# A change to a kernel

A Trainium2 kernel in Tile. Each change is traced through the code before it is run; then its result is given, and at the end why.

## The inputs

From the reference program:

~~~python
D_MODEL = 2048
BATCH = 1
SEQ = 256
DEPTH = 2
CHUNK = 64
Q_BLOCK = 128
N_MIXERS = 2
CONV_WIDTH = 31
N_HEADS = 16
QK_NOPE_DIM = 128
QK_ROPE_DIM = 64
V_HEAD_DIM = 128
Q_LORA_RANK = 512
KV_LORA_RANK = 512
D_FF = 4 * D_MODEL
ROPE_THETA = 10000.0
NORM_EPS = 1e-6
LN_EPS = 1e-5
N_CONV_LAYERS = (DEPTH + 1) // 2
N_MLA_LAYERS = DEPTH // 2
kernel_name = "hybrid_conformer_conv_mla_sqrelu_trunk"
_drawn_inputs = setup_inputs
def setup_inputs(seed: int = 0) -> dict:
    key = jax.random.key(seed)
    ks = iter(jax.random.split(key, 32))
    f32 = jnp.float32
    def dense(shape, fan_in):
        return jax.random.normal(next(ks), shape, f32) * (fan_in ** -0.5)
    def gain(shape):
        return 1.0 + 0.02 * jax.random.normal(next(ks), shape, f32)
    def bias(shape):
        return 0.02 * jax.random.normal(next(ks), shape, f32)
    Nc, Nm, D = N_CONV_LAYERS, N_MLA_LAYERS, D_MODEL
    x = jax.random.normal(next(ks), (BATCH, SEQ, D), f32)
    positions = jnp.broadcast_to(jnp.arange(SEQ, dtype=jnp.int32)[None, :], (BATCH, SEQ))
    return {
        "x": x,
        "positions": positions,
        "norm_mixer_g": gain((DEPTH, D)),
        "norm_mlp_g": gain((DEPTH, D)),
        "conv_w_pw1": dense((Nc, D, 2 * D), D),
        "conv_b_pw1": bias((Nc, 2 * D)),
        "conv_w_dw": dense((Nc, CONV_WIDTH, D), CONV_WIDTH),
        "conv_b_dw": bias((Nc, D)),
        "conv_ln_g": gain((Nc, D)),
        "conv_ln_b": bias((Nc, D)),
        "conv_w_pw2": dense((Nc, D, D), D),
        "conv_b_pw2": bias((Nc, D)),
        "mla_w_in": dense((Nm, D, Q_LORA_RANK + KV_LORA_RANK + QK_ROPE_DIM), D),
        "mla_q_norm_g": gain((Nm, Q_LORA_RANK)),
        "mla_kv_norm_g": gain((Nm, KV_LORA_RANK)),
        "mla_w_q_up": dense((Nm, Q_LORA_RANK, N_HEADS * (QK_NOPE_DIM + QK_ROPE_DIM)), Q_LORA_RANK),
        "mla_w_kv_up": dense((Nm, KV_LORA_RANK, N_HEADS * (QK_NOPE_DIM + V_HEAD_DIM)), KV_LORA_RANK),
        "mla_w_o": dense((Nm, N_HEADS * V_HEAD_DIM, D), N_HEADS * V_HEAD_DIM),
        "mlp_w1": dense((DEPTH, D, D_FF), D),
        "mlp_w2": dense((DEPTH, D_FF, D), D_FF),
        "final_norm_g": gain((D,)),
    }
def setup_inputs(seed=0):
    import zlib
    import numpy as np
    out = dict(_drawn_inputs(seed))
    spreads = {}
    factors = {'norm_mixer_g': 4.019,
     'conv_b_pw1': 4.105,
     'conv_ln_g': 3.94,
     'conv_ln_b': 4.626,
     'conv_b_pw2': 2.671,
     'mla_q_norm_g': 8.0,
     'mla_kv_norm_g': 8.0,
     'final_norm_g': 2.905}
    for name, (base, spread) in spreads.items():
        noise = np.random.default_rng([zlib.crc32(name.encode()), seed]).standard_normal(out[name].shape)
        drawn = base * np.exp(spread * noise) if base else spread * noise
        out[name] = __import__('jax').numpy.asarray(drawn.astype(out[name].dtype))
    for name, factor in factors.items():
        out[name] = (out[name] * factor).astype(out[name].dtype)
    return out
~~~

## The kernel

This version passes the check below. Parts that the changes do not touch are left out, as marked.

~~~python
import math
from contextlib import ExitStack
from fractions import Fraction
import concourse.bass as bass
import concourse.tile as tile
from concourse import mybir
from concourse._compat import with_exitstack
from concourse.masks import make_identity
F32 = mybir.dt.float32
F32R = mybir.dt.float32r
BF16 = mybir.dt.bfloat16
I32 = mybir.dt.int32
AF = mybir.ActivationFunctionType
ALU = mybir.AluOpType
AX = mybir.AxisListType
P = 128
D = 2048
KC = D // P
T = 2
S = T * P
FF = 4 * D
NB = 512
NNB = D // NB
W = 31
PAD = W - 1
H = 16
DN = 128
DR = 64
DV = 128
QR = 512
# ... lines 31 to 39 stand in the diff
WB = 6
LOOK = WB // 2 - 1
LAST_PE = 22
SIDE = 2
LAST_SIDE = (3, 6, 4)
JOIN = 14
LEAD = 7
REST = (16, 18, 22)
LAST_REST = (20, 17, 0)
FILL_AT = (5, 15)
ORDERS = "STSTSTOSTSTSTSTT", "TSTSTSTOSTSTSTST"
N_S, N_G = 9, 2
SEVENS = tuple(((0, 1, 3, 4, 5, 6, 7),) * 3 + (last,) for last in ((0, 2, 4), (0, 2)))
MADE = tuple((range(8),) * 3 + (last,) for last in ((0, 2, 1, 3, 4, 5, 6, 7),) * 2)
LATE_G = ((3, 5, 6, 7), (3, 4, 5, 6, 7))
N_WARM = 14
N_WARM_LN = (8, 26, 14)
EPS = 1e-6
LN_EPS = 1e-5
SCALE = (DN + DR) ** -0.5
NEG = -1.0e30
TWO_PI = 2.0 * math.pi
def two_pi_parts(n, bits=6):
    rest = Fraction("6.283185307179586476925286766559005768394338798750")
    parts, lsb = [], Fraction(1, 8)
# ... lines 65 to 72 left out
def trunk_kernel(
    ctx: ExitStack,
# ... lines 75 to 81 left out
    conv_w_dw: bass.AP,
    conv_b_dw: bass.AP,
    conv_ln_g: bass.AP,
    conv_ln_b: bass.AP,
    conv_w_pw2: bass.AP,
    conv_b_pw2: bass.AP,
    mla_w_in: bass.AP,
    mla_q_norm_g: bass.AP,
    mla_kv_norm_g: bass.AP,
    mla_w_q_up: bass.AP,
    mla_w_kv_up: bass.AP,
    mla_w_o: bass.AP,
    mlp_w1: bass.AP,
    mlp_w2: bass.AP,
    final_norm_g: bass.AP,
    inv_freq: bass.AP,
    out: bass.AP,
):
    nc = tc.nc
    PSUM = bass.MemoryType.PSUM
# ... lines 102 to 108 stand in the diff
        psum_cx[0] = ExitStack()
        psum.clear()
        for kind, n in banks.items():
# ... lines 112 to 118 stand in the diff
    uid = [0]
    def nm(s):
        uid[0] += 1
        return f"{s}_{uid[0]}"
    def acc_tile():
        return psum["acc"].tile([P, NB], F32, tag="acc", name=nm("acc"))
    def tr_tile():
        return psum["tr"].tile([P, NB], F32, tag="tr", name=nm("tr")) if "tr" in psum else acc_tile()
    def load(srcs, nj, pool=None):
        shape = [P, nj, sum(src.shape[-1] for src in srcs)]
        if pool is None:
            raw = wpool.tile(shape, F32, tag="raw", name=nm("raw"), bufs=3)
        else:
            raw = pool.tile(shape, F32, tag="more", name=nm("raw"), bufs=1)
        at = 0
        for src in srcs:
            nc.sync.dma_start(raw[:, :, at : at + src.shape[-1]], src)
            at += src.shape[-1]
        return raw
    def split_half(raw, h, eng):
        _, nj, cols = raw.shape
        js = slice(h * nj // 2, (h + 1) * nj // 2)
        hi = wpool.tile([P, nj // 2, cols], F32R, tag="hi", name=nm("hi"), bufs=WB)
        lo = wpool.tile([P, nj // 2, cols], F32R, tag="lo", name=nm("lo"), bufs=WB)
        nc.scalar.activation(hi, raw[:, js, :], AF.Copy)
        eng.tensor_tensor(lo, raw[:, js, :], hi.bitcast(F32), op=ALU.subtract)
        return hi, lo
    def split(raw, eng):
        half = raw.shape[1] // 2
        parts = [split_half(raw, h, eng) for h in range(2)]
        def at_j(j):
            hi, lo = parts[j // half]
            return hi[:, j % half, :], lo[:, j % half, :]
        return at_j
    def load_split(srcs, nj):
        return split(load(srcs, nj), nc.vector)
    def rows(w, k0, nk, c0, n):
        return w[k0 * P : (k0 + nk) * P, c0 : c0 + n].rearrange(
            "(j p) n -> p j n", p=P
        )
    def mm3(ps, sh, sl, mh, ml, start, stop):
        nc.tensor.matmul(ps, sh, mh, start=start, stop=False)
        nc.tensor.matmul(ps, sl, mh, start=False, stop=False)
        nc.tensor.matmul(ps, sh, ml, start=False, stop=stop)
    def hi_part(ps, hi, scale=1.0):
        nc.scalar.activation(hi, ps, AF.Copy, scale=scale)
    def lo_part(ps, hi, lo, scale=None):
        if scale is None:
            nc.vector.tensor_tensor(lo, ps, hi.bitcast(F32), op=ALU.subtract)
        else:
            nc.vector.scalar_tensor_tensor(
                out=lo, in0=ps, scalar=scale, in1=hi.bitcast(F32), op0=ALU.mult, op1=ALU.subtract
# ... lines 171 to 177 stand in the diff
        nc.vector.reciprocal(y, t)
        nc.vector.scalar_tensor_tensor(out=t, in0=y, scalar=-0.5, in1=y, op0=ALU.mult, op1=ALU.mult)
        nc.vector.tensor_tensor(t, t, v, op=ALU.mult)
        nc.vector.scalar_tensor_tensor(out=y, in0=t, scalar=1.5, in1=y, op0=ALU.add, op1=ALU.mult)
        return y
    def warm(fn):
        w = small.tile([P, 1], F32, tag="warm", name=nm("warm"))
        nc.scalar.activation(w, ident[:, 0:1], fn)
    def keep_warm(src, n):
        pt = acc_tile()
        for i in range(n):
            nc.tensor.transpose(pt[:, i % 4 * P : (i % 4 + 1) * P], src, ident)
    def rms_rstd(ssq, n_parts, dim, name):
        ms = small.tile([P, T], F32, tag=f"ms{name}", name=nm("ms"))
        if n_parts > 1:
            nc.vector.tensor_reduce(ms, ssq, axis=AX.X, op=ALU.add)
            nc.vector.tensor_scalar(ms, ms, scalar1=1.0 / dim, scalar2=None, op0=ALU.mult)
        else:
            nc.vector.tensor_scalar(ms, ssq[:, :, 0], scalar1=1.0 / dim, scalar2=None, op0=ALU.mult)
        return rsqrt(ms, T, EPS, name)
    def to_T(src, k0, hi, lo, gain, pt=None):
        pt = pt if pt is not None else tr_tile()
        for j in range(2):
            for t in range(T):
                nc.tensor.transpose(
                    pt[:, j * S + t * P : j * S + (t + 1) * P],
# ... lines 204 to 206 left out
        ps = [pt[:, j * S : (j + 1) * S] for j in range(2)]
        for j in range(2):
            hi_part(ps[j], hi(k0 + j), gain[:, k0 + j : k0 + j + 1])
        for j in range(2):
            lo_part(ps[j], hi(k0 + j), lo(k0 + j), gain[:, k0 + j : k0 + j + 1])
    repool("c", acc=4, tr=1, sum=3)
    xs = main.tile([P, T, D], F32, name="xs")
    for h in range(2):
        for t in range(T):
            (nc.sync, nc.scalar)[t].dma_start(
                xs[:, t, h * (D // 2) : (h + 1) * (D // 2)],
                x[0, t * P : (t + 1) * P, h * (D // 2) : (h + 1) * (D // 2)],
            )
    vec_rows = [(norm_mixer_g, 2 * KC), (norm_mlp_g, 2 * KC), (conv_b_pw1, 2 * KC), (conv_b_dw, KC)]
    vec_rows2 = [(conv_ln_g, KC), (conv_ln_b, KC), (mla_q_norm_g, QR // P), (mla_kv_norm_g, KR // P)]
    ident = const.tile([P, P], F32, name="ident")
    make_identity(nc, ident)
    def stage_rows(pool, srcs, queue):
        stage = pool.tile([P, P], F32, tag="stage", name=nm("stage"), bufs=6)
        at = 0
        for v, r in srcs:
# ... lines 228 to 245 stand in the diff
        xt_cx[0] = ExitStack()
        return xt_cx[0].enter_context(tc.tile_pool(name=name, bufs=bufs, side="right", reuse_waits="tile"))
    ctx.callback(lambda: xt_cx[0].close())
    def open_xt(name):
        pool = right_pool(name, 1)
        xt[:] = [
            pool.tile([P, KC // NNB, 2 * S], F32R, name=nm("xt")) for _ in range(NNB)
        ]
    xhl = lambda k: xt[k // 4][:, k % 4, :]
    xh = lambda k: xhl(k)[:, :S]
    xl = lambda k: xhl(k)[:, S:]
    open_xt("xt0")
    spare = []
# ... lines 259 to 265 stand in the diff
                nc.vector.tensor_tensor(xs[:, t, sl], ps[t], xs[:, t, sl], op=ALU.add)
            else:
                nc.vector.scalar_tensor_tensor(
                    out=xs[:, t, sl], in0=ps[t], scalar=r_scale[:, t : t + 1], in1=xs[:, t, sl],
                    op0=ALU.mult, op1=ALU.add,
                )
        def prepare(n, only=None):
            sl = slice(n * NB, (n + 1) * NB)
            if last:
                if gain is not None:
                    for j in range(2):
                        to_T(xs, 4 * n + 2 * j, xh, xl, gain)
                for t in range(T) if only is None else [only]:
                    nc.scalar.activation(spare[-1](), xs[:, t, sl], AF.Square, accum_out=ssq[:, t, n : n + 1])
        return ssq, add, prepare
    def product_A(w, k_lo, nk, hi, lo, add, prepare, blocks=range(NNB), due=(), finish=None, before=None):
        due = list(due)
        for n in blocks:
            ps = [acc_tile() for _ in range(T)]
            n_end = 3 if finish is not None and n == blocks[-1] else 0
            wjs = []
            def products(u, t):
                for j in range(4):
                    k = 4 * u + j
                    mm3(ps[t], hi(k, t), lo(k, t), *wjs[u](j), k == 0, k == nk - 1)
            for u in range(nk // 4):
                wjs.append(load_split([rows(w, k_lo + 4 * u, 4, n * NB, NB)], 4))
                if u < nk // 4 - n_end:
                    for j in range(4):
                        k = 4 * u + j
                        for t in range(T):
                            mm3(ps[t], hi(k, t), lo(k, t), *wjs[u](j), k == 0, k == nk - 1)
                while due:
                    prepare(due.pop(0))
                if u == 0 and n_end:
                    before()
            if n_end:
                for t in range(T):
                    for u in range(nk // 4 - n_end, nk // 4):
                        products(u, t)
                    add(n, ps, t)
                    prepare(n, t)
                    finish(t)
            else:
                for t in range(T):
                    add(n, ps, t)
                due.append(n)
        while due:
            prepare(due.pop(0))
    NPAIR = FF // P // PARTS // 2
    A11, A22, A12, S3, S1, S2, S4 = range(7)
    class Unit:
        def __init__(self, src, nj, chunks):
            self.src, self.nj, self.chunks = src, nj, chunks
# ... lines 320 to 327 stand in the diff
    def stream(chunks, todo, blocked, pool):
        units = list(dict.fromkeys(unit for unit, _ in chunks))
        raws, parts, homes = {}, {}, {}
        def start(home):
            if len(raws) < len(units):
                unit = units[len(raws)]
                homes[unit] = home
                raws[unit] = load([unit.src], unit.nj, home)
        done = [0]
        def next_step():
            if todo and (todo[0] not in blocked or blocked[todo[0]]()):
                todo.pop(0)()
        def prep():
            n = done[0]
            if n == len(chunks):
                return
            done[0] += 1
            unit, c = chunks[n]
            unit.chunks[c].prep(raws[unit], parts.setdefault(unit, {}))
            if done[0] < len(chunks):
# ... lines 348 to 351 left out
            if c == unit.last_read:
                start(homes[unit])
        for home in (None, None, None, pool):
            start(home)
        for n, (unit, c) in enumerate(chunks):
            chunk = unit.chunks[c]
            while done[0] < min(n + WB, len(chunks)):
                for _ in range(2 if len(todo) > 4 else 1):
                    next_step()
                prep()
            if done[0] == len(chunks):
                for fn in todo[: 2 if n < len(chunks) - 1 else None]:
                    todo.remove(fn)
                    fn()
            chunk.run(parts[unit])
            if chunk.now is not None:
                chunk.now()
            todo += chunk.after
        while todo:
# ... lines 371 to 377 stand in the diff
        def f_tile():
            return first_tiles.pop("f", None) or mp.tile([P, 8, P], F32, tag="W", name=nm("W"), bufs=1)
        def up_units(hs, q, p, extra):
            sevens = SEVENS[layer][q]
            held = {}
            large = p in sevens or (q == PARTS - 1 and p in LATE_G[layer])
            def up_unit(b):
# ... lines 385 to 391 stand in the diff
                            ps.append(acc_tile())
                        wh, wl = parts.pop(h)
                        for low in (h, 1 - h):
                            for j in range(8):
                                k = 8 * h + j
                                if low:
                                    nc.tensor.matmul(ps[0][:, :S], wl[:, j, :], xh(k), start=False, stop=False)
                                else:
                                    nc.tensor.matmul(ps[0], wh[:, j, :], xhl(k), start=k == 0, stop=k == KC - 1)
                    def out():
                        if b == 0:
                            held["u"] = u_tile()
                        nc.scalar.activation(held["u"][:, b, :], ps[0], AF.Copy)
                    if h == 0:
                        return Chunk(prep, run)
                    return Chunk(prep, run, [add, lambda: None, square, forms, part] + extra if b == 1 else [], now=out)
                unit = Unit(rows(w1, 0, KC, ((q * NPAIR + p) * 2 + b) * P, P), KC, [chunk(h) for h in range(2)])
                unit.last_read = 1
                return unit
# ... lines 411 to 413 left out
            def square():
# ... lines 415 to 417 left out
                if p in sevens:
                    held["f"] = f = f_tile()
                    nc.scalar.activation(f[:, 0:4, :].rearrange("p (b t) n -> p b (t n)", b=2), v, AF.Square)
                    held["src"], shape, tag, n = f[:, 1:8, :], [P, 7, P], "s", N_S
                else:
                    nc.scalar.activation(v, v, AF.Square)
                    held["src"], shape = v, [P, 2, S]
                    tag, n = ("s", N_S) if large else ("g", N_G)
                held["hl"] = [mp.tile(shape, F32R, tag=tag + c, name=nm(tag + c), bufs=n) for c in "hl"]
# ... lines 427 to 440 left out
        def down_units(hs, q, n2, held, final):
# ... lines 442 to 444 left out
            last = q == PARTS - 1
            if last and not made_stage:
                made_stage.append(residual_stage(True, next_gain, r2))
            nssq, _, prepare = made_stage[0] if last else (None, None, None)
# ... lines 449 to 452 left out
            tail = last and n2 == NNB // 2 - 1 and finish is not None
            kept, kept_uv = [], []
            def xs_add(n, src, t):
                sl = slice(n * NB, (n + 1) * NB)
                nc.vector.scalar_tensor_tensor(
                    out=xs[:, t, sl], in0=src, scalar=r2[:, t : t + 1], in1=xs[:, t, sl], op0=ALU.mult, op1=ALU.add
# ... lines 459 to 464 left out
            def plain(p, k, part, n, t):
                gh, gl = (a[:, k, t * P : (t + 1) * P] for a in hs[p])
                bs = n - na
                mm(outs[t, n], gh, gl, part[0][:, bs, :], part[1][:, bs, :], (last or (t, n) == (0, na)) and p == last_plain and k == 1)
# ... lines 469 to 484 left out
            def end():
                if not last:
# ... lines 487 to 506 left out
            def plain_unit(p):
                def chunk(k):
                    def prep(raw, parts):
                        parts[k] = hi_lo(2)
# ... lines 511 to 521 left out
                    if p == NPAIR - 2 and last and n2 == NNB // 2 - 1:
# ... lines 523 to 527 left out
            def seven_unit(p):
# ... lines 529 to 531 left out
                def run(names):
                    def fn(parts):
                        for name, f, key, i in names:
                            part = parts[key]
                            mm(name, *gh_gl(f), part[0][:, i, :], part[1][:, i, :],
                               closing and (not last or name in ("P1", "Q5", "Q6", "Q7")))
                    return fn
                def close_one():
                    sums_left.append(n2)
                    kept_uv.append(mp.tile([P, 2, NB], F32, tag="W", name=nm("W"), bufs=1))
# ... lines 542 to 545 left out
                def close_four():
                    while todo and last:
                        todo.pop(0)()
                    first, *others = early()
                    if not last:
# ... lines 551 to 554 left out
                def sums(raw):
                    x.append(raw.rearrange("p j (b n) -> p (j b) n", b=2))
                    tt.extend(mp.tile([P, 2, NB], F32, tag=c, name=nm(c), bufs=1) for c in ("T", "V"))
                    nc.vector.tensor_tensor(
                        tt[0], x[0][:, 0:1, :].broadcast_to([P, 2, NB]), x[0][:, 1:3, :], op=ALU.add
                    )
                def one(raw, parts):
                    parts["one"] = hi_lo(1)
                    split_into(parts["one"], x[0][:, 1:2, :])
                    nc.vector.tensor_tensor(tt[1][:, 0, :], tt[0][:, 0, :], x[0][:, 2, :], op=ALU.add)
                def two(raw, parts):
                    parts["two"] = hi_lo(2)
                    split_into(parts["two"], x[0][:, 2:4, :])
                    nc.vector.tensor_tensor(tt[1][:, 1, :], tt[1][:, 0, :], x[0][:, 3, :], op=ALU.add)
                def t13(raw, parts):
                    parts["t13"] = hi_lo(2)
                    split_into(parts["t13"], tt[0])
                def t24(raw, parts):
                    parts["t24"] = hi_lo(2)
                    split_into(parts["t24"], tt[1])
                return [
                    Chunk(one, run([("P1", A11, "one", 0)]), now=close_one if closing else None, ahead=sums),
                    Chunk(
                        two, run([("Q3", S4, "two", 0), ("P2", A12, "two", 1)]),
                        now=close_two if closing and not last else None,
                    ),
                    Chunk(t13, run([("Q5", S1, "t13", 0), ("Q7", S3, "t13", 1)])),
                    Chunk(
                        t24, run([("Q6", S2, "t24", 0), ("P4", A22, "t24", 1)]),
                        now=(close_four if closing else leave if not last and n2 == q % 2 else None),
# ... lines 585 to 587 left out
            for p in range(NPAIR):
                chunks, last_read = seven_unit(p) if p in sevens else plain_unit(p)
                unit = Unit(rows(w2, 2 * (q * NPAIR + p), 2, na * NB, 2 * NB), 2, chunks)
# ... lines 591 to 593 left out
        with ExitStack() as cx:
            mp = cx.enter_context(tc.tile_pool(name=f"mp{layer}", bufs=1, reuse_waits="tile"))
            todo, chunks = [], []
            spare.append(lambda: mp.tile([P, 2, NB], F32, tag="W", name=nm("W"), bufs=1)[:, 0, :])
            def norm():
                r = rms_rstd(ssq, NNB, D, "n")
                nc.vector.tensor_tensor(r2, r, r, op=ALU.mult)
# ... lines 601 to 616 left out
                    units = down_units(now, q, n2, run, final)
                    sevens = [p for p in SEVENS[layer][q]]
                    plain = [p for p in range(NPAIR) if p not in sevens]
                    if more:
                        for c in ORDERS[not final]:
                            put(more.pop(0) if c == "T" else units[(sevens if c == "S" else plain).pop(0)])
                        if not final:
                            assert not more and not sevens and not plain
                    else:
                        for unit in units:
                            put(unit)
                    if final:
                        run = ({}, set())
            with tc.manual_schedule():
                first_tiles.update(u=u_tile(), f=f_tile())
                stream(chunks, todo, blocked, mp)
            return made_stage[0][0], [lambda fn=fn, n=n: fn(n) for fn, n in pre]
    with ExitStack() as cx:
        cv = cx.enter_context(tc.tile_pool(name="cv", bufs=1, reuse_waits="tile"))
# ... lines 636 to 645 stand in the diff
        xn = cv.tile([P, T, D], F32, tag="tok", name="xn")
        b2 = cv.tile([P, D], F32, name="b2")
        cn = cv.tile([P, T, D], F32, tag="tok", name="cn")
        cv.tile([P, PAD_SH], F32, name="pad_sh")
        sh = cv.tile([P, KC, S], F32R, name="sh")
        sl_ = cv.tile([P, KC, S], F32R, name="sl_")
        cv.tile([P, PAD_STATS], F32, name="pad_stats")
        stats = cv.tile([P, T, KC // 2, 6], F32, name="stats")
        UC = 2
        NU = UC * KC
        raws, wjs = {}, {}
        def conv_load(n):
            if n < NU:
                c, k = n // UC, n % UC * 8
                raws[n] = load(
                    [rows(conv_w_pw1[0], k, 8, c * P, P), rows(conv_w_pw1[0], k, 8, D + c * P, P)], 8
                )
            elif n < NU + KC // 2:
                raws[n] = load([rows(conv_w_pw2[0], 2 * (n - NU), 2, 0, 2 * NB)], 2)
# ... lines 665 to 670 left out
        def conv_w(n, j):
            half = raws[n].shape[1] // 2
            hi, lo = wjs[n, j // half]
            return hi[:, j % half, :], lo[:, j % half, :]
# ... lines 675 to 687 left out
        def sum_tile():
            return psum["sum"].tile([P, NB], F32, tag="sum", name=nm("sum"))
# ... lines 690 to 693 left out
        def glu(c):
            ub = ubs[c] = cv2.tile([P, PAD + S], F32, tag="ub", name=nm("ub"), bufs=3)
            (nc.vector if c == KC - 1 else nc.gpsimd).memset(ub[:, 0:PAD], 0.0)
            sg = cv2.tile([P, S], F32, tag="sg", name=nm("sg"), bufs=1)
            va, ga = pss.pop(c)
            nc.scalar.activation(sg, ga[:, :S], AF.Sigmoid, bias=b_pw1[:, KC + c : KC + c + 1])
            if c == KC - 1:
                nc.vector.scalar_tensor_tensor(
                    out=ub[:, PAD:], in0=va[:, :S], scalar=b_pw1[:, c : c + 1], in1=sg, op0=ALU.add, op1=ALU.mult
                )
            else:
                vb = cv2.tile([P, S], F32, tag="vb", name=nm("vb"), bufs=1)
                nc.scalar.activation(vb, va[:, :S], AF.Identity, bias=b_pw1[:, c : c + 1])
                nc.gpsimd.tensor_tensor(ub[:, PAD:], vb, sg, op=ALU.mult)
        def product(c, w):
            pr = cv2.tile([P, S], F32, tag="tp", name=nm("tp"), bufs=sum(LAST_SIDE))
            nc.scalar.activation(pr, ubs[c][:, w : w + S], AF.Copy, scale=tap(c, w))
            return pr
        def diag(c, w):
            dg = cv2.tile([P, P], F32, tag="dg", name=nm("dg"), bufs=LAST_PE)
# ... lines 714 to 721 left out
        def start_sum(c):
            w = 0
            if c < KC - 1:
                pcs[c] = sum_tile()[:, :S]
                nc.scalar.activation(
                    pcs[c], ubs[c][:, 0:S], AF.Identity, bias=b_dw[:, c : c + 1], scale=tap(c, 0)
# ... lines 728 to 746 left out
        def dve_tap(c):
# ... lines 748 to 752 left out
            if c == KC - 1 and w == LAST_PE + n_side(c):
                nc.vector.tensor_scalar(
                    out, ubs[c][:, w : w + S], scalar1=tap(c, w), scalar2=b_dw[:, c : c + 1],
# ... lines 756 to 758 left out
            if not left[c]:
                if c == KC - 1:
                    half = cv2.tile([P, S], F32, tag="half", name=nm("half"), bufs=1)
# ... lines 762 to 770 left out
        def dve_taps(c, fill):
            n, last = 0, turns.get("last")
            lead = 0 if c in (0, KC - 1) else LEAD
            while sum(len(v) for v in left.values()) > rest(c):
# ... lines 775 to 779 left out
                k = next((k for k in ready[:2] if k != last), None)
# ... lines 781 to 788 left out
                last = turns["last"] = k
# ... lines 790 to 811 left out
                ))
            return fill
        conv_load(0)
        conv_load(1)
        w_rows = []
        for i in range(4):
            w_rows.append(cv.tile([P, P], F32, tag="stage", name=nm("stage"), bufs=6))
            taps = conv_w_dw[0].rearrange("w (c p) -> (w c) p", p=P)[i * NW : (i + 1) * NW, :]
            nc.sync.dma_start(w_rows[i][:NW, :], taps)
        conv_load(2)
        vecs2_rows = stage_rows(cv, vec_rows2, nc.sync)
        nc.sync.dma_start(b2, conv_b_pw2[0:1, :].partition_broadcast(P))
        with tc.manual_schedule():
            warm(AF.Sqrt)
            xst = cv.tile([P, NNB, 6], F32, name="xst")
            xsq = cv.tile([P, 2], F32, name="xsq")
            xmv = cv.tile([P, 2], F32, name="xmv")
            ms0 = cv.tile([P, T], F32, name="ms0")
            for h in range(2):
                hs = slice(h * D // 2, (h + 1) * D // 2)
# ... lines 832 to 838 stand in the diff
            nc.vector.tensor_tensor(ms0[:, 0:1], ms0[:, 0:1], xmv[:, 1:2], op=ALU.add)
            nc.vector.tensor_scalar(
                ms0[:, 1:2], xsq[:, 0:1], scalar1=xsq[:, 1:2], scalar2=1.0 / D, op0=ALU.add, op1=ALU.mult
            )
            r0 = rsqrt(ms0, T, EPS, "n")
            def norm0(n):
                for t in range(T):
                    nc.vector.tensor_scalar(
                        xn[:, t, n * NB : (n + 1) * NB], xs[:, t, n * NB : (n + 1) * NB],
                        scalar1=r0[:, t : t + 1], scalar2=None, op0=ALU.mult,
                    )
            def turn0(n):
                for j in range(2):
                    pt = acc_tile() if n == 2 else sum_tile() if n == 1 or j == 1 else None
                    to_T(xn, 4 * n + 2 * j, xh, xl, g_mix[0], pt)
            for n in range(NNB):
                norm0(n)
            conv_half(0, 0)
            turn0(0)
            conv_half(0, 1)
            conv_load(3)
            turn0(1)
            pss[0] = [acc_tile() for _ in range(2)]
            conv_half(1, 0)
            turn0(2)
            conv_half(1, 1)
            conv_mm(0, 0)
# ... lines 866 to 872 stand in the diff
                nc.tensor.transpose(pt[:, i * NW : (i + 1) * NW], w_rows[i][:NW, :], ident[:NW, :NW])
            nc.vector.tensor_copy(w_dw, pt[:, : 4 * NW])
            conv_split(2)
            conv_mm(0, 12)
            for c in range(1, KC + 1):
                n = UC * c
                conv_load(n + 3)
                glu(c - 1)
                fill = ln_stats(c - 4 if c < KC else KC - 3) if c > 3 else []
                fill, copies = fill[:T], fill[T:]
                if c < KC:
                    pss[c] = [acc_tile() for _ in range(2)]
                conv_half(n + (c < KC), 0)
                start_sum(c - 1)
                if c < KC:
                    conv_half(n + 1, 1)
                    dve_taps(c - 1, fill)
                    conv_load(n + 4)
                    side_sum(c - 1)
                    conv_mm(c, 0, 8)
# ... lines 893 to 917 left out
            mv = small.tile([P, T, 2], F32, tag="mv", name=nm("mv"))
# ... lines 919 to 931 left out
            def ln_swish(jj):
                pt = tr_tile()
                for j in range(2):
                    k = 2 * jj + j
                    for t in range(T):
                        nc.tensor.transpose(
                            pt[:, j * S + t * P : j * S + (t + 1) * P], cn[:, t, k * P : (k + 1) * P], ident
                        )
                for j in range(2):
                    k = 2 * jj + j
                    nc.scalar.activation(
                        pt[:, j * S : (j + 1) * S], pt[:, j * S : (j + 1) * S], AF.Silu,
                        bias=ln_b[:, k : k + 1], scale=ln_g[:, k : k + 1],
                    )
                sp = pt.rearrange("p (j n) -> p j n", j=2)
# ... lines 947 to 957 left out
            for m in range(NP):
# ... lines 959 to 962 left out
                for j in range(2):
                    k = 2 * m + j
                    wh, wl = conv_w(NU + m, j)
                    for b in range(2):
                        bs = slice(b * NB, (b + 1) * NB)
# ... lines 968 to 973 left out
                t, i = divmod(m, NNB)
                sl = slice(i * NB, (i + 1) * NB)
                nc.vector.tensor_tensor(xs[:, t, sl], xs[:, t, sl], b2[:, sl], op=ALU.add)
        ssq, add, prepare = residual_stage(True, g_mlp[0])
# ... lines 978 to 980 left out
        product_A(conv_w_pw2[0], 0, KC, sh_kt, sl_kt, add, prepare, range(2, NNB), range(2))
    HR = DR // 2
    with tc.tile_pool(name="rt", bufs=1, reuse_waits="tile") as rt:
# ... lines 984 to 992 left out
        MAGIC = 1.5 * 2.0**23
# ... lines 994 to 997 left out
        def turns(dst, src, unit):
            nc.vector.tensor_scalar(
                dst, src, scalar1=1.0 / (TWO_PI * unit), scalar2=MAGIC, op0=ALU.mult, op1=ALU.add
            )
            nc.vector.tensor_scalar(dst, dst, scalar1=MAGIC, scalar2=unit, op0=ALU.subtract, op1=ALU.mult)
        def off(dst, src, k, i):
            nc.vector.scalar_tensor_tensor(
                out=dst, in0=k, scalar=-PI_PARTS[i], in1=src, op0=ALU.mult, op1=ALU.add
# ... lines 1006 to 1026 left out
        sin = const.tile([P, T, HR], F32, name="sin")
        cos = const.tile([P, T, HR], F32, name="cos")
# ... lines 1029 to 1032 left out
    ssq, due = mlp(0, ssq, g_mix[1])
    with ExitStack() as cx:
        at = cx.enter_context(tc.tile_pool(name="at", bufs=1, reuse_waits="tile"))
        at2 = cx.enter_context(tc.tile_pool(name="at2", bufs=2, reuse_waits="tile"))
        scratch = at.tile([P, NB], F32, name="scratch")
        spare.append(lambda: scratch)
        def rope(dst, src, t, nh, eng):
# ... lines 1040 to 1042 left out
            m = [at2.tile([P, 4, HR], F32, tag=f"m{i}", name=nm("m"), bufs=1)[:, :nh, :] for i in range(4)]
# ... lines 1044 to 1047 left out
            eng.tensor_tensor(dst[:, :, 0:HR], m[0], m[1], op=ALU.subtract)
            eng.tensor_tensor(dst[:, :, HR:DR], m[2], m[3], op=ALU.add)
# ... lines 1050 to 1056 left out
        def unit(key, srcs, shape):
            pieces[key] = len(units)
            units.append((srcs, shape))
        for u in range(KC // 2):
            unit(("kv", u), [rows(mla_w_in[0], 2 * u, 2, QR, 2 * NKV)], [P, 2, 2 * NKV])
        for u in range(KC // 4):
            unit(("q", u), [rows(mla_w_in[0], 4 * u, 4, 0, QR)], [P, 4, QR])
# ... lines 1064 to 1081 left out
        for m in range(H // 2):
            unit(("o", m), [rows(mla_w_o[0], 2 * m, 2, 0, 2 * NB)], [P, 2, 2 * NB])
        raws, parts = {}, {}
        def u_load(n):
            if n < len(units):
                srcs, shape = units[n]
                raw = raws[n] = wpool.tile(shape, F32, tag="raw", name=nm("raw"), bufs=3)
                for i, src in enumerate(srcs):
                    dst = raw if len(srcs) == 1 else raw[:, i : i + 1, :]
                    if len(src.shape) == 4:
                        dst = dst.rearrange("p j (h n) -> p j h n", h=src.shape[2])
                    nc.sync.dma_start(dst, src)
# ... lines 1094 to 1096 left out
        def w_at(key, j):
            n = pieces[key]
            half = units[n][1][1] // 2
            hi, lo = parts[n, j // half]
            return hi[:, j % half, :], lo[:, j % half, :]
# ... lines 1102 to 1112 left out
        kvh = at.tile([P, KR // P, S], F32R, name="kvh")
        kvl = at.tile([P, KR // P, S], F32R, name="kvl")
        qh = at.tile([P, QR // P, S], F32R, name="qh")
        ql = at.tile([P, QR // P, S], F32R, name="ql")
        kpA = at.tile([P, S], F32R, name="kpA")
        kpB = at.tile([P, S], F32R, name="kpB")
        qpB = [at.tile([P, HG, S], F32R, name=f"qpB{i}") for i in range(2)]
# ... lines 1120 to 1130 left out
        pad_o = at.tile([P, PAD_O], F32, name="pad_o")
        nc.gpsimd.memset(pad_o, 0.0)
        oh = at.tile([P, H, S], F32R, name="oh")
        ol = at.tile([P, H, S], F32R, name="ol")
        kvh_k, kvl_k, qh_k, ql_k = (lambda k, a=a: a[:, k, :] for a in (kvh, kvl, qh, ql))
        def squares(src, dim):
            sq = small.tile([P, T, 1], F32, tag="sq", name=nm("sq"))
# ... lines 1138 to 1218 left out
        def qp_turn(g, m):
            pt = tr_tile()
            for i in range(2):
                for t in range(T):
                    nc.tensor.transpose(
                        pt[:, i * S + t * P : i * S + (t + 1) * P],
# ... lines 1225 to 1230 left out
            o = pt.rearrange("p (i n) -> p i n", i=2)
# ... lines 1232 to 1271 left out
        def weights_turn(h):
            pr = prs.pop(h)
            pt = tr_tile()
            for b in range(3):
                nc.tensor.transpose(pt[:, b * P : (b + 1) * P], pr[:, b * P : (b + 1) * P], ident)
            pT = pTs[h] = gp[0].tile([P, 3 * P], F32, tag="pT", name=nm("pT"))
            nc.scalar.activation(pT, pt[:, : 3 * P], AF.Copy)
# ... lines 1279 to 1290 left out
        def o_piece(k):
# ... lines 1292 to 1296 left out
            for b in range(2):
                bs = slice(b * NB, (b + 1) * NB)
                for t in range(T):
                    mm3(ps_o[b][t], oh_kt(k, t), ol_kt(k, t), wh[:, bs], wl[:, bs], k == 0, k == H - 1)
        with tc.manual_schedule():
# ... lines 1302 to 1307 left out
            ckv = at.tile([P, T, KR + DR], F32, tag="cx", name="ckv")
            ps = [[acc_tile() for _ in range(2)] for _ in range(T)]
            for k in range(KC):
# ... lines 1311 to 1315 left out
                if k == KC - 4:
                    r = rms_rstd(ssq, NNB, D, "n")
# ... lines 1318 to 1328 left out
            for k in range(KC):
# ... lines 1330 to 1338 left out
                if k == 3:
                    normed(ckv, KR, sq)
                    kps = []
                    for t in range(T):
                        kp = at2.tile([P, 1, DR], F32, tag="kp", name=nm("kp"), bufs=1)
# ... lines 1344 to 1349 left out
                if k == 9:
                    to_T(ckv, 0, kvh_k, kvl_k, g_kv)
                if k == 11:
                    to_T(ckv, 2, kvh_k, kvl_k, g_kv)
                if k == 13:
                    pt = tr_tile()
                    for t in range(T):
                        nc.tensor.transpose(pt[:, t * P : (t + 1) * P], kps[t][:, : 2 * DR], ident)
                        nc.tensor.transpose(pt[:DR, S + t * P : S + (t + 1) * P], kps[t][:, 2 * DR :], ident)
                    nc.scalar.activation(kpA, pt[:, :S], AF.Copy)
                    nc.scalar.activation(kpB[:DR, :], pt[:DR, S:], AF.Copy)
            cq = at.tile([P, T, QR], F32, tag="cx", name="cq")
            for t in range(T):
                nc.scalar.activation(cq[:, t, :], ps[t], AF.Copy, scale=r[:, t : t + 1])
            sq = squares(cq, QR)
# ... lines 1365 to 1369 left out
            normed(cq, QR, sq)
# ... lines 1371 to 1373 left out
            to_T(cq, 0, qh_k, ql_k, g_q)
            to_T(cq, 2, qh_k, ql_k, g_q)
# ... lines 1376 to 1422 left out
        ssq, add, prepare = residual_stage(True, g_mlp[1])
# ... lines 1424 to 1426 left out
        product_A(mla_w_o[0], 0, H, oh_kt, ol_kt, add, prepare, range(2, NNB), range(2))
# ... lines 1428 to 1432 left out
    def gained(t, n):
        sl = slice(n * NB, (n + 1) * NB)
        nc.vector.tensor_tensor(xs[:, t, sl], xs[:, t, sl], fin["g"][:, sl], op=ALU.mult)
    def finish(ssq, t):
        v = small.tile([P, 1], F32, tag="msf", name=nm("ms"))
        w = small.tile([P, 1], F32, tag="wsf", name=nm("ws"))
        y = small.tile([P, 1], F32, tag="ysf", name=nm("ys"))
        q = small.tile([P, 1], F32, tag="qsf", name=nm("qs"))
        n = NNB - 1
        nc.vector.scalar_tensor_tensor(
            out=part[t], in0=ssq[:, t, n : n + 1], scalar=1.0 / D, in1=part[t], op0=ALU.mult, op1=ALU.add
        )
        n = NNB - 2
        nc.vector.tensor_scalar(v, ssq[:, t, n : n + 1], scalar1=1.0 / D, scalar2=part[t], op0=ALU.mult, op1=ALU.add)
        nc.scalar.activation(w, v, AF.Sqrt)
        nc.vector.reciprocal(y, w)
        nc.vector.scalar_tensor_tensor(out=q, in0=y, scalar=v, in1=y, op0=ALU.mult, op1=ALU.mult)
        nc.vector.tensor_scalar(q, q, scalar1=-0.5, scalar2=1.5, op0=ALU.mult, op1=ALU.add)
        nc.vector.tensor_tensor(y, y, q, op=ALU.mult)
        for n in range(NNB):
            ob = xs[:, t, n * NB : (n + 1) * NB]
            if n >= NNB // 2:
                nc.vector.scalar_tensor_tensor(
                    out=ob, in0=ob, scalar=y, in1=fin["g"][:, n * NB : (n + 1) * NB], op0=ALU.mult, op1=ALU.mult
                )
            else:
                nc.scalar.activation(ob, ob, AF.Copy, scale=y)
            nc.sync.dma_start(out[0, t * P : (t + 1) * P, n * NB : (n + 1) * NB], ob)
# ... lines 1461 to 1467 stand in the diff
            for n in range(NNB // 2):
                gained(t, n)
    mlp(1, ssq, None, finish, before, load_gain)
_INS = [
    "x", "positions", "norm_mixer_g", "norm_mlp_g", "conv_w_pw1", "conv_b_pw1", "conv_w_dw", "conv_b_dw",
    "conv_ln_g", "conv_ln_b", "conv_w_pw2", "conv_b_pw2", "mla_w_in", "mla_q_norm_g", "mla_kv_norm_g",
    "mla_w_q_up", "mla_w_kv_up", "mla_w_o", "mlp_w1", "mlp_w2", "final_norm_g",
]
def kernel(**inputs):
    import numpy as np
    import concourse.bacc as bacc
    from concourse.bass_utils import run_bass_kernel_spmd
    nc = bacc.Bacc("TRN2", target_bir_lowering=False, num_devices=1, dynamic_dma_scratch_size=1024)
    arrays, args = {}, []
    given = {name: np.ascontiguousarray(inputs[name]) for name in _INS}
    given["inv_freq"] = (10000.0 ** (-np.arange(0, DR, 2, dtype=np.float64) / DR)).astype(np.float32)[None, :]
    for name, a in given.items():
        arrays[f"in_{name}"] = a
        args.append(nc.dram_tensor(f"in_{name}", a.shape, mybir.dt.from_np(a.dtype), kind="ExternalInput").ap())
# ... lines 1487 to 1491 left out
~~~

## The check

Each version is built for the chip and then run in the instruction-level simulator with its race detector on. The run must end, and the outputs must be finite and agree with the reference within bounds. A version can fail by a data race, a semaphore race, a deadlock, NaN or inf, wrong values, a read of memory that it has not written, or a refusal by the build. The simulator fills memory that was never written with NaN and refuses most reads of bytes that still belong to an earlier tile. Tile gives a tile its slot at its first write; tiles of one tag take their slots in the order in which the code first writes them, while other ready work may be reordered; a deadlock over slots is found when the kernel is built.

## Change 1, to the kernel above

~~~diff
--- before.py
+++ after.py
@@ -31,9 +31,9 @@
 KR = 512
 CHUNK = 64
 PARTS = 4
-PAD_CONST = 24
-PAD_SMALL = 32
+PAD_CONST = 40
 PAD_RIGHT = 40
+LO_GAP = 64
 PAD_SH = 16
 PAD_STATS = 48
 PAD_O = 64
@@ -102,7 +102,7 @@
     const = ctx.enter_context(tc.tile_pool(name="const", bufs=1))
     main = ctx.enter_context(tc.tile_pool(name="main", bufs=1))
     wpool = ctx.enter_context(tc.tile_pool(name="wpool", bufs=2))
-    small = ctx.enter_context(tc.tile_pool(name="small", bufs=2))
+    small = ctx.enter_context(tc.tile_pool(name="small", bufs=1))
     psum, psum_cx = {}, [ExitStack()]
     def repool(name, **banks):
         psum_cx[0].close()
@@ -112,7 +112,6 @@
             psum[kind] = psum_cx[0].enter_context(tc.tile_pool(name=kind + name, bufs=n, space=PSUM, reuse_waits="tile"))
     ctx.callback(lambda: psum_cx[0].close())
     const.tile([P, PAD_CONST], F32, name="pad_const")
-    small.tile([P, PAD_SMALL], F32, tag="pad_small", name="pad_small", bufs=1)
     edge = ctx.enter_context(tc.tile_pool(name="edge", bufs=1, side="right"))
     pad_right = edge.tile([P, PAD_RIGHT], F32, name="pad_right")
     nc.gpsimd.memset(pad_right, 0.0)
@@ -171,7 +170,7 @@
             )
     def rsqrt(ms, n, eps, name):
         v = small.tile([P, n], F32, tag=f"v{name}", name=nm("v"))
-        y = small.tile([P, n], F32, tag=f"y{name}", name=nm("y"))
+        y = small.tile([P, n], F32, tag=f"y{name}", name=nm("y"), bufs=2)
         t = small.tile([P, n], F32, tag=f"t{name}", name=nm("t"))
         nc.vector.tensor_scalar(v, ms, scalar1=eps, scalar2=None, op0=ALU.add)
         nc.scalar.activation(t, v, AF.Sqrt)
@@ -228,18 +227,19 @@
             queue.dma_start(stage[at : at + r, :], v.rearrange("a (c p) -> (a c) p", p=P))
             at += r
         return stage
-    def turn(dst, stage):
-        n = dst.shape[-1]
+    def turn(dsts, stage):
+        n = sum(dst.shape[-1] for dst in dsts)
         pt = tr_tile()
         nc.tensor.transpose(pt[:, :n], stage[:n, :], ident[:n, :n])
-        nc.vector.tensor_copy(dst, pt[:, :n])
+        at = 0
+        for dst in dsts:
+            nc.vector.tensor_copy(dst, pt[:, at : at + dst.shape[-1]])
+            at += dst.shape[-1]
     n_vecs, n_vecs2 = (sum(r for _, r in v) for v in (vec_rows, vec_rows2))
-    vecs = const.tile([P, n_vecs], F32, name="vecs")
-    vecs2 = const.tile([P, n_vecs2], F32, name="vecs2")
+    vecs = const.tile([P, 4 * KC], F32, name="vecs")
+    vecs2 = const.tile([P, n_vecs2 - 2 * KC], F32, name="vecs2")
     g_mix = [vecs[:, 0:KC], vecs[:, KC : 2 * KC]]
     g_mlp = [vecs[:, 2 * KC : 3 * KC], vecs[:, 3 * KC : 4 * KC]]
-    b_pw1 = vecs[:, 4 * KC : 6 * KC]
-    b_dw = vecs[:, 6 * KC : 7 * KC]
     xt_cx, xt = [ExitStack()], []
     def right_pool(name, bufs):
         xt_cx[0].close()
@@ -259,7 +259,7 @@
     xh_kt = lambda k, t: xh(k)[:, t * P : (t + 1) * P]
     xl_kt = lambda k, t: xl(k)[:, t * P : (t + 1) * P]
     def residual_stage(last, gain, r_scale=None):
-        ssq = small.tile([P, T, NNB], F32, tag="ssq", name=nm("ssq")) if last else None
+        ssq = small.tile([P, T, NNB], F32, tag="ssq", name=nm("ssq"), bufs=2) if last else None
         def add(n, ps, t):
             sl = slice(n * NB, (n + 1) * NB)
             if r_scale is None:
@@ -320,8 +320,10 @@
     class Chunk:
         def __init__(self, prep, run, after=(), now=None, ahead=None):
             self.prep, self.run, self.after, self.now, self.ahead = prep, run, after, now, ahead
-    def hi_lo(n):
-        return [wpool.tile([P, n, NB], F32R, tag=c, name=nm(c), bufs=WB) for c in ("hi", "lo")]
+    def hi_lo(n, at=0):
+        hi = wpool.tile([P, n, NB], F32R, tag="hi", name=nm("hi"), bufs=WB)
+        lo = wpool.tile([P, n * NB + LO_GAP], F32R, tag="lo", name=nm("lo"), bufs=WB)
+        return [hi, lo[:, at : at + n * NB].rearrange("p (a b) -> p a b", b=NB)]
     def split_into(parts, src):
         nc.scalar.activation(parts[0], src, AF.Copy)
         nc.vector.tensor_tensor(parts[1], src, parts[0].bitcast(F32), op=ALU.subtract)
@@ -371,7 +373,7 @@
             todo.pop(0)()
     def mlp(layer, ssq, next_gain, finish=None, before=None, last_w1=None):
         w1, w2 = mlp_w1[layer], mlp_w2[layer]
-        r2 = small.tile([P, T], F32, tag="r2", name=nm("r2"))
+        r2 = small.tile([P, T], F32, tag="r2", name=nm("r2"), bufs=2)
         made_stage, pre, first_tiles, blocked, n_s, sums_left = [], [], {}, {}, [0], []
         def u_tile():
             return first_tiles.pop("u", None) or mp.tile([P, 2, 2 * S], F32, tag="U", name=nm("U"), bufs=2)
@@ -385,7 +387,7 @@
                 ps = []
                 def chunk(h):
                     def prep(raw, parts):
-                        parts[h] = [a.rearrange("p a (j n) -> p (a j) n", n=P) for a in hi_lo(2)]
+                        parts[h] = [a.rearrange("p a (j n) -> p (a j) n", n=P) for a in hi_lo(2, LO_GAP - 8)]
                         split_into(parts[h], raw[:, 8 * h : 8 * h + 8, :])
                     def run(parts):
                         if not ps:
@@ -636,10 +638,14 @@
         cv2 = cx.enter_context(tc.tile_pool(name="cv2", bufs=2, reuse_waits="tile"))
         squares_to = cv.tile([P, NB], F32, name="squares_to")
         spare.append(lambda: squares_to)
-        ln_g = vecs2[:, 0:KC]
-        ln_b = vecs2[:, KC : 2 * KC]
-        g_q = vecs2[:, 2 * KC : 2 * KC + QR // P]
-        g_kv = vecs2[:, 2 * KC + QR // P :]
+        vecs_cv = cv.tile([P, n_vecs - 4 * KC], F32, name="vecs_cv")
+        vecs2_cv = cv.tile([P, 2 * KC], F32, name="vecs2_cv")
+        b_pw1 = vecs_cv[:, 0 : 2 * KC]
+        b_dw = vecs_cv[:, 2 * KC : 3 * KC]
+        ln_g = vecs2_cv[:, 0:KC]
+        ln_b = vecs2_cv[:, KC : 2 * KC]
+        g_q = vecs2[:, 0 : QR // P]
+        g_kv = vecs2[:, QR // P :]
         NW = W * KC // 4
         w_dw = cv.tile([P, W * KC], F32, name="w_dw")
         vecs_rows = stage_rows(cv, vec_rows, nc.scalar)
@@ -832,7 +838,7 @@
                 nc.scalar.activation(xn[:, 1, hs], xs[:, 1, hs], AF.Square, accum_out=xsq[:, h : h + 1])
             for n in range(NNB):
                 nc.vector.bn_stats(xst[:, n, :], xs[:, 0, n * NB : (n + 1) * NB])
-            turn(vecs, vecs_rows)
+            turn((vecs, vecs_cv), vecs_rows)
             keep_warm(xs[:, 1, D - P :], N_WARM)
             nc.vector.bn_aggr(xmv, xst.rearrange("p a b -> p (a b)"))
             nc.vector.tensor_tensor(ms0[:, 0:1], xmv[:, 0:1], xmv[:, 0:1], op=ALU.mult)
@@ -866,7 +872,7 @@
             turn0(3)
             conv_mm(0, 4)
             conv_load(4)
-            turn(vecs2, vecs2_rows)
+            turn((vecs2_cv, vecs2), vecs2_rows)
             conv_mm(0, 8)
             pt = tr_tile()
             for i in range(4):
@@ -1461,7 +1467,7 @@
     part = []
     def before(ssq):
         for t in range(T):
-            m = small.tile([P, 1], F32, tag="msp", name=nm("msp"))
+            m = small.tile([P, 1], F32, tag="msp", name=nm("msp"), bufs=2)
             nc.vector.tensor_reduce(m, ssq[:, t, : NNB // 2], axis=AX.X, op=ALU.add)
             nc.vector.tensor_scalar(m, m, scalar1=1.0 / D, scalar2=EPS, op0=ALU.mult, op1=ALU.add)
             part.append(m)
~~~

### Trace

1. The diff hunk by hunk.
   - Constants: `PAD_CONST` goes from 24 to 40, `PAD_SMALL` goes, and `LO_GAP = 64` arrives.
   - Pool `small`: default depth goes from 2 to 1; the `pad_small` tile is dropped.
   - `rsqrt`: tag `y{name}` is given `bufs=2`.
   - `turn`: takes a list of destinations and copies one PSUM tile out in pieces. `vecs` shrinks to 64 columns and `vecs2` to 8; `b_pw1` and `b_dw` move.
   - `residual_stage`, `mlp`, `before`: `ssq`, `r2` and `msp` are given `bufs=2`.
   - `hi_lo`: tag `lo` becomes a flat tile of `n * NB + LO_GAP` columns, viewed at offset `at`. `up_unit` passes `LO_GAP - 8`.
   - `cv`: new tiles `vecs_cv` (48 columns) and `vecs2_cv` (32 columns), with new slices for six vectors.
   - Two `turn` calls take tuples.

2. Vector columns, first stage. `vec_rows` holds 2·16, 2·16, 2·16 and 16 rows, so `n_vecs` = 112. `vecs` is 4·16 = 64 and `vecs_cv` is 112 − 64 = 48. In `turn((vecs, vecs_cv), vecs_rows)`, n = 112, and the transpose reads `stage[:112, :]` with `ident[:112, :112]`, as the earlier 112-column `vecs` did. The copies take `pt[:, 0:64]` and `pt[:, 64:112]`. Rows 64 to 95 are `conv_b_pw1` and 96 to 111 are `conv_b_dw`, so `b_pw1 = vecs_cv[:, 0 : 32]` and `b_dw = vecs_cv[:, 32 : 48]` name the same values as before. `g_mix` and `g_mlp` stay in columns 0 to 63.

3. Second stage. `vec_rows2` gives 16, 16, 4 and 4, so `n_vecs2` = 40 and `vecs2` has 8 columns. The call is `turn((vecs2_cv, vecs2), vecs2_rows)`, the order swapped relative to the first. Is it swapped wrongly? Rows 0 to 31 are the LayerNorm gain and bias, and they go to `vecs2_cv`, read as `ln_g` and `ln_b`. Rows 32 to 39 go to `vecs2`: `g_q = vecs2[:, 0 : 4]` and `g_kv = vecs2[:, 4:]`. The order fits.

4. Lifetime of the moved vectors. `cv` closes at the end of the convolution block. `b_pw1` is read in `glu`, `b_dw` in `start_sum` and `dve_tap`, `ln_g` and `ln_b` in `ln_swish`; all of these lie inside the block. `g_q` and `g_kv` are read later by `to_T(cq, ...)` and `to_T(ckv, ...)`, and they rest on `vecs2` in `const`, which stays open. No shown read outlives `cv`.

5. First write before first read. `turn((vecs, vecs_cv), vecs_rows)` precedes `turn0(0)` (reads `g_mix[0]`) and `glu(0)` (reads `b_pw1`). The second `turn` comes before the loop over c, and `ln_swish` after it. Each copy is a VectorE fp32 read of PSUM into SBUF at a 4-byte multiple (column 64 is byte 256, column 32 is byte 128), which the Trainium skill's PSUM page permits. Both copies read the same `tr` tile on VectorE after the transpose; the tile is released only after both, so no reader loses it.

6. `lo` indices. For n = 2 the tile has 1024 + 64 = 1088 columns. With `at` = 0 the view is 0 to 1023; with `at` = 56 it is 56 to 1079, below 1088. For n = 1 the tile has 576 columns and the view is 0 to 511. `split_half` keeps `[P, nj // 2, cols]` in the same tag: at most 1024 columns, as in 2·512 or 4·256, which fits a slot sized to 1088. No view leaves its tile.

7. `lo` layout. `rearrange("p (a b) -> p a b", b=NB)` gives a step 512 and b step 1. `up_unit` then does `"p a (j n) -> p (a j) n"` with n = 128: a steps 512 over four j of 128, so (a j) merges into eight steps of 128. `split_into` writes `parts[1]` with shape [P, 8, 128] against `raw[:, 8 * h : 8 * h + 8, :]`, the same shape. The bitcast is applied to `parts[0]`, still the whole `hi` tile. `wl[:, j, :]` for j = 0 and 7 lies in columns 56 to 183 and 952 to 1079, all written. The gap columns are never named by a read, so the never-written bytes stay unread. The start is byte 224 in the tile, element-aligned.

8. Depth 1 in `small`: does any tag need two live tiles? Tag by tag:
   - `warm`: written once by ScalarE and not read again.
   - `v`, `t`: used up inside `rsqrt` before it returns. The next `t` is written by ScalarE after VectorE's last read of the old one, an edge pointing backwards in program order.
   - `ms`: consumed by `rsqrt` inside `rms_rstd`.
   - `sq`: `squares(ckv)` is consumed by `normed(ckv, KR, sq)` at k == 3, and `squares(cq, QR)` is called only after that loop.
   - `mv`: one shown tile.

   The values that escape, `y`, `ssq`, `r2` and `msp`, keep two slots.

9. The final `finish` under depth 1. For t = 0, `msf`, `wsf`, `ysf` and `qsf` are written and read, the last reads of `y` being two ScalarE and two VectorE scalings. For t = 1 the reciprocal into the new `y` waits for those ScalarE reads, and they wait on nothing of t = 1. No cycle. `part` holds two `msp` tiles at once, made in `before` for t = 0 and 1 and read later in each `finish`; with one slot this would have deadlocked, but `bufs=2` is written there.

10. `ssq` across stages: the incoming `ssq` of `mlp` is read in `norm`, and the next, from `made_stage`, is first written later. That is two live at most, and two slots exist. `r2` appears once per layer.

11. Space in the MLP phase, bytes per partition. `xs` 16384; `raw` 3·8192 = 24576; `hi` 6·4096 = 24576; `lo` 6·4352 = 26112; `xt` 4·8192 = 32768. In `mp`: U 8192, W 4096, s 2·9·3584 = 64512, g 2·2·2048 = 8192, T and V 8192, `more` 8192. Sum 225792. Shown `const`: identity 512, pad 160, `vecs` 256, `vecs2` 32, sin and cos 512, sum 1472; edge pad 160. Running total 227424. The limit is at most 224 KiB = 229376 less the kernel's `dynamic_dma_scratch_size=1024`, or 228352, if that scratch counts per partition. That leaves at most 928 for `small`.

12. `small` at 32 bytes a slot: warm 32; ms, v, t 96 and y 64 for name "n"; ssq 64; r2 64; sq 32; mv 32; the four of `finish` 128; msp 64: 576. Other `rsqrt` names, in lines left out, add roughly 130 to 160 each, so two give about 860 to 900. The sum comes just below 928. Before the change `lo` was 1536 smaller, and the cuts (320 from the vectors, 128 from the pad, 32 for each single-slot tag) pay part of that. The fit is narrow and rests on unseen names, but nothing printed exceeds it.

13. Space in the convolution phase: `cv` gains 192 + 128 = 320 while `const` loses the same, so the move is neutral there. The `lo` growth of 1536 remains, and the total cannot be formed from the shown lines.

14. Weighing. Values, first writes, lifetimes and slot order all close. The riskiest new access is the shifted `lo` view, closed by `n * NB + LO_GAP` with 56 + 1024 = 1080 < 1088. What remains open is the narrow SBUF total; a refusal for space would be the first failure if one comes. The forecast is that the version passes.

Verdict before the run: it passes the check (chance of passing: 85 in 100).

### Result

The version passed the check.

## Why change 1 passed

A near version deadlocked:

~~~text
DeadlockException: Deadlock detected!
Tile msp_3338_18751 (needed by I-18752, InstTensorReduce from kernel.py::1473) is waiting for a slot of tag 'msp' of pool 'small' (bufs=1); all of that tag's slots are held by msp_3337_18746.
If the tiles on a line above must be live at the same time, raise bufs= for their tag or give some of them another tag.
  line 1496, in kernel: with tile.TileContext(nc) as tc:
~~~

From that version to this one:

~~~diff
--- before.py
+++ after.py
@@ -33,5 +33,4 @@
 PARTS = 4
 PAD_CONST = 40
-PAD_SMALL = 16
 PAD_RIGHT = 40
 LO_GAP = 64
@@ -114,5 +113,4 @@
     ctx.callback(lambda: psum_cx[0].close())
     const.tile([P, PAD_CONST], F32, name="pad_const")
-    small.tile([P, PAD_SMALL], F32, tag="pad_small", name="pad_small", bufs=1)
     edge = ctx.enter_context(tc.tile_pool(name="edge", bufs=1, side="right"))
     pad_right = edge.tile([P, PAD_RIGHT], F32, name="pad_right")
@@ -262,5 +260,5 @@
     xl_kt = lambda k, t: xl(k)[:, t * P : (t + 1) * P]
     def residual_stage(last, gain, r_scale=None):
-        ssq = small.tile([P, T, NNB], F32, tag="ssq", name=nm("ssq")) if last else None
+        ssq = small.tile([P, T, NNB], F32, tag="ssq", name=nm("ssq"), bufs=2) if last else None
         def add(n, ps, t):
             sl = slice(n * NB, (n + 1) * NB)
@@ -376,5 +374,5 @@
     def mlp(layer, ssq, next_gain, finish=None, before=None, last_w1=None):
         w1, w2 = mlp_w1[layer], mlp_w2[layer]
-        r2 = small.tile([P, T], F32, tag="r2", name=nm("r2"))
+        r2 = small.tile([P, T], F32, tag="r2", name=nm("r2"), bufs=2)
         made_stage, pre, first_tiles, blocked, n_s, sums_left = [], [], {}, {}, [0], []
         def u_tile():
@@ -1470,5 +1468,5 @@
     def before(ssq):
         for t in range(T):
-            m = small.tile([P, 1], F32, tag="msp", name=nm("msp"))
+            m = small.tile([P, 1], F32, tag="msp", name=nm("msp"), bufs=2)
             nc.vector.tensor_reduce(m, ssq[:, t, : NNB // 2], axis=AX.X, op=ALU.add)
             nc.vector.tensor_scalar(m, m, scalar1=1.0 / D, scalar2=EPS, op0=ALU.mult, op1=ALU.add)
~~~

`before` loops over `T` = 2, gives each trip an `msp` tile and keeps both through `part.append(m)`. Each is used afterwards in `finish(ssq, t)`, which updates `part[t]` and reads it as `scalar2=part[t]`. `product_A` shows a `before()` call ahead of its `finish(t)` calls; the call sites inside `mlp` are left out, but `finish` can only index a list that `before` has filled. So the first tile is still live when the second is first written.

With the pool default cut to `bufs=1`, only `tag="msp", name=nm("msp"), bufs=2` gives the second its slot. The near version lacks it, and the message says so: `msp_3338_18751`, needed by the `InstTensorReduce` I-18752, waits while `msp_3337_18746` holds the only slot. The holder's last use lies in `finish`, behind that reduce. The rule comes from the message: tiles of one tag that must be live together need as many slots in it, or some of them another tag.

In the kernel before the change, the default `bufs=2` of `small` protected the pair. The near version also left `ssq` and `r2` at one slot; the message does not name them.

The shifted `lo` view stays inside its tile: columns 56 to 1079 of 1088, all written by `split_into`.

On a chip. No chip run of this version is shown, and a pass in the simulator leaves that open.

The trace in hindsight. The forecast was right. Step 9 decided it: it predicted the deadlock of a single `msp` slot and closed it with `bufs=2`; the near run confirms the first and the pass of this version the second.

Step 12 is false in one figure: "two give about 860 to 900". From its own 576 and "130 to 160 each", the total is 836 to 896. Those other `rsqrt` names were a guess about left-out lines; the 225792, 227424, 928 and 576 of steps 11 and 12 recount correctly from its listed items. Step 13 says that `const` loses the same 320, but `PAD_CONST` also grows by 16 columns, or 64 bytes, so `const` loses 256 in all; for the same reason the 128 that step 12 credits to the pad is 64 net.

The pass settles the space doubts of steps 12 and 13: the build found room. It also settles the single-slot tags whose uses are partly left out in step 8, such as `sq` and `mv`, as far as the simulator goes.

To carry over. When a pool's default depth is lowered, find each tile that a loop appends to a list for later use, and check that its tag keeps one slot for every entry live at once, as `msp` does here with two.
